# A change to a kernel

A Trainium2 kernel in raw Bass. Each change is traced through the code before it is run; then its result is given, and at the end why.

## The inputs

From the reference program:

~~~python
D_MODEL = 1024
BATCH = 1
SEQ = 128
DEPTH = 1
DEC_BATCH = 1
DEC_SEQ = 512
PAST_LEN = 256
GRID_W = 64
D_ATTN = D_MODEL // 2
HEAD_DIM = 64
N_HEADS_A = D_ATTN // HEAD_DIM
WIN_ROWS = 8
WIN_COLS = 16
D_POOL = D_MODEL // 4
POOL_WINDOWS = (2, 4, 8, 16)
POOL_GROUP_DIM = D_POOL // len(POOL_WINDOWS)
D_CONV = D_MODEL // 4
CONV_WIDTH = 31
D_MIX = D_ATTN + D_POOL + D_CONV
D_IN = 3 * D_ATTN + D_POOL + 2 * D_CONV
N_EXPERTS = 16
N_GROUPS = 4
EXPERTS_PER_GROUP = N_EXPERTS // N_GROUPS
TOP_K = 2
D_FF = 512
EPS = 1e-6
kernel_name = "hybrid_natten_pool_conformer_moe_diffusion_step"
_drawn_inputs = setup_inputs
def setup_inputs(seed: int = 0) -> dict:
    key = jax.random.key(seed)
    ks = jax.random.split(key, 32)
    def nrm(k, shape, s):
        return jax.random.normal(k, shape, jnp.float32) * s
    return {
        "x_prompt": nrm(ks[0], (BATCH, SEQ, D_MODEL), 1.0),
        "x_sample": nrm(ks[1], (DEC_BATCH, DEC_SEQ, D_MODEL), 1.0),
        "cache_k": nrm(ks[2], (DEC_BATCH, DEPTH, PAST_LEN, N_HEADS_A, HEAD_DIM), 1.0),
        "cache_v": nrm(ks[3], (DEC_BATCH, DEPTH, PAST_LEN, N_HEADS_A, HEAD_DIM), 1.0),
        "c": nrm(ks[4], (DEC_BATCH, D_MODEL), 1.0),
        "c_ctx": nrm(ks[5], (D_MODEL,), 1.0),
        "w_ada": nrm(ks[6], (DEPTH, D_MODEL, 6 * D_MODEL), 0.5 * D_MODEL ** -0.5),
        "b_ada": nrm(ks[7], (DEPTH, 6 * D_MODEL), 0.02),
        "norm1_g": 1.0 + nrm(ks[8], (DEPTH, D_MODEL), 0.1),
        "norm2_g": 1.0 + nrm(ks[9], (DEPTH, D_MODEL), 0.1),
        "w_in": nrm(ks[10], (DEPTH, D_MODEL, D_IN), D_MODEL ** -0.5),
        "w_out": nrm(ks[11], (DEPTH, D_MIX, D_MODEL), D_MIX ** -0.5),
        "rpb": nrm(ks[12], (DEPTH, N_HEADS_A, 2 * WIN_ROWS - 1, 2 * WIN_COLS - 1), 0.1),
        "pool_w": nrm(ks[13], (DEPTH, len(POOL_WINDOWS), POOL_GROUP_DIM, POOL_GROUP_DIM), POOL_GROUP_DIM ** -0.5),
        "pool_scale": 1.0 + nrm(ks[14], (DEPTH, D_POOL), 0.1),
        "conv_w": nrm(ks[15], (DEPTH, CONV_WIDTH, D_CONV), CONV_WIDTH ** -0.5),
        "conv_b": nrm(ks[16], (DEPTH, D_CONV), 0.02),
        "conv_ln_g": 1.0 + nrm(ks[17], (DEPTH, D_CONV), 0.1),
        "conv_ln_b": nrm(ks[18], (DEPTH, D_CONV), 0.02),
        "conv_pw_w": nrm(ks[19], (DEPTH, D_CONV, D_CONV), D_CONV ** -0.5),
        "conv_pw_b": nrm(ks[20], (DEPTH, D_CONV), 0.02),
        "w_router": nrm(ks[21], (D_MODEL, N_EXPERTS), D_MODEL ** -0.5),
        "b_router": nrm(ks[22], (N_EXPERTS,), 0.01),
        "moe_w_gate": nrm(ks[23], (DEPTH, N_EXPERTS, D_MODEL, D_FF), D_MODEL ** -0.5),
        "moe_w_up": nrm(ks[24], (DEPTH, N_EXPERTS, D_MODEL, D_FF), D_MODEL ** -0.5),
        "moe_w_down": nrm(ks[25], (DEPTH, N_EXPERTS, D_FF, D_MODEL), D_FF ** -0.5),
        "final_g": 1.0 + nrm(ks[26], (D_MODEL,), 0.1),
    }
def setup_inputs(seed=0):
    import zlib
    import numpy as np
    out = dict(_drawn_inputs(seed))
    spreads = {}
    factors = {'cache_k': 3.01,
     'rpb': 8.0,
     'pool_scale': 2.688,
     'conv_b': 6.061,
     'conv_ln_g': 2.879,
     'conv_ln_b': 6.258,
     'conv_pw_b': 8.0}
    for name, (base, spread) in spreads.items():
        noise = np.random.default_rng([zlib.crc32(name.encode()), seed]).standard_normal(out[name].shape)
        drawn = base * np.exp(spread * noise) if base else spread * noise
        out[name] = __import__('jax').numpy.asarray(drawn.astype(out[name].dtype))
    for name, factor in factors.items():
        out[name] = (out[name] * factor).astype(out[name].dtype)
    return out
~~~

## The kernel

This version passes the check below. Parts that the changes do not touch are left out, as marked.

~~~python
from contextlib import ExitStack
import numpy as np
import concourse.bass as bass
from concourse import mybir
from concourse.alu_op_type import AluOpType as ALU
ACT = mybir.ActivationFunctionType
F32 = mybir.dt.float32
U32 = mybir.dt.uint32
I32 = mybir.dt.int32
AX = mybir.AxisListType
P = 128
D = 1024
KD = D // P
NCTX = 128
NLAT = 512
NTOK = NLAT + NCTX
TT = NTOK // P
# ... lines 18 to 25 left out
FC = DFF // P
TAPS = 31
HALO = TAPS // 2
EPS = 1e-6
NEG = -1e30
PADP = 8
LP = NLAT + 2 * PADP + NCTX + 2 * PADP
LC = NLAT + 2 * HALO + NCTX + 2 * HALO
CTXP = NLAT + 2 * PADP
CTXC = NLAT + 2 * HALO
NACC = LC - 2 * HALO
# ... lines 37 to 53 left out
CW = [("ident", P), ("tri", P), ("ones", P), ("iota", P), ("tok", TT), ("tie", 16),
# ... lines 55 to 61 left out
VR2 = [("norm2_g", 8), ("pool_scale", 2), ("conv_b", 2), ("conv_ln_g", 2), ("conv_ln_b", 2), ("conv_pw_b", 2)]
# ... lines 63 to 68 left out
for _n, _w in VR2:
    VO[_n] = (_o, _w)
    _o += _w
NCW = _o
def shape_constants():
# ... lines 74 to 77 left out
    put("ident", np.eye(P))
# ... lines 79 to 93 left out
    put("cols2", 0.0)
    put("fold", p[:, None] % 32 == np.arange(16)[None, :])
    put("thr", P * np.arange(8)[None, :])
    gq, qc = p // 64, p % 64 // 8
    k = np.arange(256)
    gk, kc = k // 64, k % 64 // 8
    m = np.zeros((P, 3, 256))
    for v, t in enumerate((0, 1, 3)):
        qcol = (2 * t + gq) * 8 + qc
        kcol = (2 * t - 1 + gk) * 8 + kc
        cs = np.clip(qcol - WC // 2, 0, COLS - WC)
        ok = (kcol[None] >= cs[:, None]) & (kcol[None] < cs[:, None] + WC) & (kcol[None] >= 0) & (kcol[None] < COLS)
        m[:, v] = np.where(ok, 0.0, NEG)
    put("mask", m.reshape(P, 768))
    return c
# ... lines 109 to 118 stand in the diff
    plan += [(("ck", i), "A") for i in range(2)]
    plan += [(("k", m), "A") for m in range(4)] + [(("kc",), "A"), (("adT", 6), "A"), (("ada", 7), "A")]
    plan += [(("mu",), "D"), (("muc",), "D")]
    plan += [(("v", m), "A") for m in range(2)] + [(("var",), "D"), (("varc",), "D")]
    plan += [(("v", m), "A") for m in range(2, 4)] + [(("vc",), "A"), (("adT", 7), "A"), (("ada", 8), "A")]
    plan += [(("ko",), "A"), (("pl", 0), "A"), (("pl", 1), "A"), (("plc",), "A"), (("adT", 8), "A")]
    for j in range(STEPS):
        scores = [(("S", 2 * j + u), "A") for u in range(2) if j < PAIRS]
        turned = [(("PT", 2 * j - 2 + u), "A") for u in range(2) if 1 <= j < PAIRS + 1]
        others = [(key, "D" if key[0] in ("Sc", "wo") else "A") for key in BESIDE.get(j, ())]
        plan += turned + scores + others if evacuation or j >= PAIRS else scores + turned + others
        if j >= 5 and j % 4 == 1:
            plan.append((("R", j // 4 - 1), "D"))
    plan += [(("PTc", 0), "A"), (("PTc", 1), "A"), (("wo", 0, 1), "D"), (("wo", 1, 0), "D"), (("aT", 4), "A")]
    for i in range(1, TT + LAG):
        if 1 < i < TT:
            plan.append((("wo", i, 0), "D"))
        if i >= LAG:
            plan += [(("hT", i - LAG, 0), "A"), (("hT", i - LAG, 1), "A")]
        if i < TT:
            plan.append((("wo", i, 1), "D"))
        if i >= TT:
            plan += [(("lgT", i - TT), "A"), (("lg", i - TT), "A")]
    plan += [(("rank",), "D"), (("first", 0), "D"), (("first", 1), "D"), (("table",), "D")]
    return plan
LAG = 2
PAIRS = 2 * H
STEPS = PAIRS + 3
BESIDE = {0: [("pw", 0)], 1: [("pw", 1)], 2: [("pwc",)], 3: [("ada", 9)], 4: [("adT", 9)], 7: [("ada", 10)],
          8: [("adT", 10)], 11: [("ada", 11)], 12: [("adT", 11)], 15: [("modT",)],
          PAIRS + 1: [("Sc", 0), ("Sc", 1)], PAIRS + 2: [("wo", 0, 0)]}
# ... lines 150 to 156 stand in the diff
ASIDE.update({("R", t): 6 + (t + 1) % 2 for t in range(4)})
BANK = {key: ASIDE.get(key, n % RING) for key, n in NTH.items()}
PRIOR = {key: next((k for k, _ in reversed(PLAN[:n]) if BANK[k] == BANK[key]), None) for key, n in NTH.items()}
# ... lines 160 to 169 stand in the diff
BEFORE = [max([p for p in range(n) if SLOT[p] == SLOT[n]], default=None) for n in range(NLOAD)]
EVEN = SLOT[-3:]
EVEN_BASE = [SLOT.count(s) for s in EVEN]
def build(nc, t):
    ctx = ExitStack()
    def sb(name, shape, dt=F32):
        return ctx.enter_context(nc.sbuf_tensor(name, shape, dt))
    def sem(name):
        return ctx.enter_context(nc.semaphore(name))
    bank = [ctx.enter_context(nc.psum_tensor(f"bank{i}", [P, 512], F32)) for i in range(8)]
    slots = sb("slots", [P, 3, 4096])
    x = sb("x", [P, TT, D])
    ra = sb("ra", [P, KD * NTOK])
    rb = sb("rb", [P, 16984])
    rc = sb("rc", [P, KD * NTOK])
    re = sb("re", [P, 5440])
    cst = sb("cst", [P, CWID])
    vecT = sb("vecT", [P, NVEC])
    cwT = sb("cwT", [P, NCW])
    cond = sb("cond", [P, KD, 32])
    adr = sb("adr", [P, P])
    mod = sb("mod", [P, 6, 2, KD])
# ... lines 192 to 205 left out
    def V(name):
        return (vecT if name in dict(VR) else cwT)[:, VO[name][0]:VO[name][0] + VO[name][1]]
    ident = K("ident")
# ... lines 209 to 232 left out
    before = rb[:, 13568 + 10 * NT:13568 + 10 * NT + (TT + 1) * NE]
    up, s1, s2 = (rc[:, i * 2 * LP:(i + 1) * 2 * LP].rearrange("p (m n) -> p m n", m=2) for i in range(3))
    mT = rc[:, :].rearrange("p (k n) -> p k n", k=KD)
    xn = re[:, 0:2048].rearrange("p (b n) -> p b n", b=2)
    junk = re[:, 2048:3072]
    junk2 = ra[:, 4096:5120]
    e0, e1, e2, e3 = 2 * LC, 2 * LC + 2 * NTOK, 2 * LC + 2 * NTOK + 2 * NACC, 2 * LC + 4 * NTOK + 2 * NACC
    yc = re[:, 0:e0].rearrange("p (m n) -> p m n", m=2)
    sg = re[:, e0:e1].rearrange("p (m n) -> p m n", m=2)
    acc = re[:, e1:e2].rearrange("p (m n) -> p m n", m=2)
    df = re[:, e2:e3].rearrange("p (m n) -> p m n", m=2)
    rs = re[:, 0:NTOK]
    mrow = re[0:64, 5312:5440]
    vrow, cwrow, rprow = re[:, 5000:5128], re[:, 5128:5256], re[:, 5256:5304]
    h2T = re[:, 0:5120].rearrange("p (k n) -> p k n", k=KD)
    xg = rc[:, 0:2048].rearrange("p (b n) -> p b n", b=2)
    xt = rc[:, 2048:4096].rearrange("p (b k n) -> p b k n", b=2, k=KD)
    hid = rc[:, 4096:5120].rearrange("p (b n) -> p b n", b=2)
    yo = re[:, 0:2048].rearrange("p (b n) -> p b n", b=2)
    gs = re[:, 2048:3072].rearrange("p (b n) -> p b n", b=2)
    hidT = re[:, 3072:4096].rearrange("p (b n) -> p b n", b=2)
    wset = [[slots[:, s, :] for s in EVEN], [odd[:, q, :] for q in range(3)]]
    fy = slots[:, :, :].rearrange("p a b -> p (a b)")[:, 0:2 * TT * D].rearrange("p (c k n) -> p c k n", c=TT, k=2)
    xg2 = ra[0:EXTRA, 3072:4096]
    xt2 = ra[:, 4096:4352].rearrange("p (k n) -> p k n", k=KD)
    gs2, hid2, hidT2, yo2 = ra[:, 4352:4480], ra[:, 4480:4608], ra[:, 4608:4736], ra[:, 4736:4992]
# ... lines 259 to 265 stand in the diff
        ssq2_ready ms2_ready sqrt2_ready hn_ready h2_ready h2_last tiles_hot rows_hot route_ready ridx_ready oi_ready
        xt_full xt_evac_a xt_evac_d gu_full silu_done hid_done hidT_full hidT_evac_a hidT_evac_d y_full y_evac_a y_evac_d bcend_in
        diag_ready sum_ready x2_ready ssq3_ready ms3_ready sqrt3_ready rms3_ready out_ready out_done
        more_in more_xt more_xt_evac more_silu more_hid more_hidT_evac more_y more_y_evac more_out
# ... lines 270 to 275 stand in the diff
    y_out = [sem(f"y_out{i}") for i in range(2)]
    fy_in = [sem(f"fy_in{i}") for i in range(TT)]
    def chained(eng, name):
        n = [0]
        def link(ins):
            n[0] += 1
            ins.then_inc(S[name], 1)
            eng.wait_ge(S[name], n[0])
        return link
    def filled(eng, *key):
        eng.wait_ge(S["psum_full"], NTH[key] + 1)
        return bank[BANK[key]]
    def emptied(eng, *key):
        eng.wait_ge(S["evac_a" if WHO[key] == "A" else "evac_d"], TURN[key])
# ... lines 290 to 321 left out
        return {P: 1, 96: 6, 64: 2}[cap(n)]
    def stored(b, n):
        return 16 * sum(pieces(m) for m in range(b, min(n, NE), 2))
    def y_stored(i, b):
        if isinstance(i, int):
            return stored(b, 2 * i + b) + 16 * max(0, i - NE // 2)
        return i * 16 + (stored(b, NE) - 16 * (NE // 2))
    block = ctx.enter_context(nc.Block())
    @block.sync
    def _(sp):
        sp.dma_start(cst[:, 0:P], t["consts"][:, 0:P]).then_inc(S["cst_in"], 16)
        for n, (key, _) in enumerate(LOADS):
            for i in range(TT) if n == 0 else ():
                if i < 4:
# ... lines 336 to 342 stand in the diff
                sp.dma_start(wr, t["w_router"].rearrange("(k p) n -> p k n", p=P)).then_inc(S["small_in"], 16)
                sp.dma_start(br, t["b_router"].rearrange("(a n) -> a n", a=1).to_broadcast([P, NE])).then_inc(S["small_in"], 16)
            if n == 7:
                sp.dma_start(ckr[:, :, :], t["cache_k"][0, 0].rearrange("(j p) h e -> p j (h e)", p=P)).then_inc(S["cachek_in"], 16)
                for j in range(2):
                    sp.dma_start(vc[:, j, :, 0:DH], t["cache_v"][0, 0, j * P:(j + 1) * P]).then_inc(S["cachev_in"], 16)
# ... lines 349 to 354 stand in the diff
                src = t["w_in"][0].rearrange("(k p) n -> p k n", p=P)[:, :, 512 * j:min(512 * j + 512, 2304)]
            else:
                src = t["w_out"][0].rearrange("(k p) n -> p k n", p=P)[:, 4 * j:4 * j + 4, :]
            if n == 13:
                sp.wait_ge(S["zeros_ready"], 1)
                sp.dma_start(t["yd"][NE * P:BIG * P, :].rearrange("(q p) n -> p q n", p=P),
                             cuts[11].unsqueeze(1).to_broadcast([P, MAXOV + 1, D])).then_inc(S["zeros_out"], 16)
                for c in (96, 64):
                    at_q = [q for q in range(NE) if CAP[q] == c]
                    rest = t["yd"][at_q[0] * P:(at_q[-1] + 1) * P, :].rearrange("(q p) n -> p q n", p=P)[c:P]
                    sp.dma_start(rest, cuts[11][0:P - c, :].unsqueeze(1).to_broadcast([P - c, len(at_q), D])).then_inc(
                        S["zeros_out"], 16)
            k, w = src.shape[1], src.shape[2]
# ... lines 368 to 374 stand in the diff
            if q < 2:
                return t["moe_w_gate" if q == 0 else "moe_w_up"][0, e].rearrange("(p k) n -> p (k n)", k=KD)
            return t["moe_w_down"][0, e].rearrange("(k p) n -> p k n", p=P)
        def load(b, q, e):
            s = w_odd[q] if b else w_slot[EVEN[q]]
            dst = wset[b][q] if q < 2 else wset[b][q].rearrange("p (k n) -> p k n", k=FC)
            sp.dma_start(dst, expert(q, e)).then_inc(s, 16)
        for q in range(3):
            sp.wait_ge(S["psum_full"], NTH[LOADS[NLOAD - 3 + q][1]] + 1)
            load(0, q, 0)
            if q == 0:
                emptied(sp, "aT", 4)
                for r in range(3):
                    load(1, r, 1)
# ... lines 389 to 422 left out
        def load_more(b, tile, n):
            at_n = slice(n + 1, n + 2) if isinstance(n, int) else bass.ds(n + 1, 1)
# ... lines 425 to 460 left out
    def _(act):
        link = chained(act, "act_chain")
        sc = nc.scalar
        def evac(out, in_, func=ACT.Copy, last=True, **kw):
            ins = sc.activation(out, in_, func, **kw)
            if last:
                ins.then_inc(S["evac_a"], 1)
        o = 0
        for name, rows in VR:
            src = t[name]
            if len(src.shape) == 2:
                src = src[0]
            act.dma_start(vrow[o:o + rows, :], src.rearrange("(a p) -> a p", p=P)).then_inc(S["vec_in"], 16)
            o += rows
        def xT(i):
            b = filled(act, "xT", i, 0)
# ... lines 477 to 489 left out
        square(0)
        emptied(act, "vec")
        act.wait_ge(S["cond_zero"], 1)
        sc.activation(cond[:, :, 0], V("c_ctx"), ACT.Silu)
        sc.activation(cond[:, :, 1], V("c"), ACT.Silu).then_inc(S["cond_ready"], 1)
        root(0)
        root(1)
        square(2)
        root(2)
        xT(0)
        square(4)
        root(3)
        root(4)
        xT(1)
# ... lines 504 to 521 stand in the diff
        for m in range(4):
            b = filled(act, "pa", m)
            dst = up[:, m, PADP:PADP + NLAT] if m < 2 else yc[:, m - 2, HALO:HALO + NLAT]
            evac(group(dst), ungroup(b[:, :]))
        b = filled(act, "pac")
        four = b[:, :].rearrange("p (m n) -> p m n", m=4)
        evac(up[:, :, CTXP + PADP:CTXP + PADP + NCTX], four[:, 0:2], last=False)
        evac(yc[:, :, CTXC + HALO:CTXC + HALO + NCTX], four[:, 2:4])
        ada(4)
        for m in range(2):
            b = filled(act, "g", m)
            evac(group(sg[:, m, 0:NLAT]), ungroup(b[:, :]), ACT.Sigmoid)
        b = filled(act, "gc")
        evac(sg[:, :, NLAT:NTOK], b[:, 0:256].rearrange("p (m n) -> p m n", m=2), ACT.Sigmoid)
        adT(4)
        ada(5)
# ... lines 538 to 542 left out
        adT(5)
        ada(6)
# ... lines 545 to 555 left out
        adT(6)
        ada(7)
        act.wait_ge(S["ones_ready"], 1)
        def swish():
            act.wait_ge(S["yn_ready"], 1)
            for m in range(2):
                for dst, src in ((sg[:, m, 0:NLAT], acc[:, m, 0:NLAT]),
                                 (sg[:, m, NLAT:NTOK], acc[:, m, CTXC:CTXC + NCTX])):
                    ins = sc.activation(dst, src, ACT.Silu, scale=V("conv_ln_g")[:, m:m + 1], bias=V("conv_ln_b")[:, m:m + 1])
            ins.then_inc(S["act_ready"], 1)
        emptied(act, "muc")
        sc.activation(sg[:, :, 0:NLAT], acc[:, :, 0:NLAT], ACT.Square)
        sc.activation(sg[:, :, NLAT:NTOK], acc[:, :, CTXC:CTXC + NCTX], ACT.Square).then_inc(S["sq_ready"], 1)
        for j in range(4):
            b = filled(act, "v", j)
            evac(vl[:, j, :, 0:DH], b[:, :].rearrange("p (h e) -> p h e", h=H))
            if j == 2:
                emptied(act, "varc")
# ... lines 574 to 577 left out
        adT(7)
        ada(8)
# ... lines 580 to 588 left out
        adT(8)
# ... lines 590 to 600 left out
        beside = {"pw": pw, "pwc": pwc, "ada": ada, "adT": adT, "modT": modT}
# ... lines 602 to 605 left out
        for j in range(STEPS):
# ... lines 607 to 616 left out
            for key in BESIDE.get(j, ()):
                if key[0] in beside:
                    beside[key[0]](*key[1:])
        for j in range(2):
            emptied(act, "Sc", j)
# ... lines 622 to 626 left out
        def rms2(i):
            emptied(act, "wo", i, 1)
# ... lines 629 to 696 left out
    def _(dve):
        link = chained(dve, "dve_chain")
        v = nc.vector
        def evac(out, in_):
            v.tensor_copy(out, in_).then_inc(S["evac_d"], 1)
        b = filled(dve, "vec")
        evac(vecT[:, :], b[:, 0:NVEC])
        def xT(i):
            b = filled(dve, "xT", i, 1)
# ... lines 706 to 719 left out
            dve.wait_ge(S["sqrt_ready"], i + 1)
            link(v.reciprocal(ss[:, 2, i:i + 1], ss[:, 1, i:i + 1]))
            v.tensor_scalar(xn[:, i % 2, :], x[:, i, :], ss[:, 2, i:i + 1], None, ALU.mult).then_inc(S["xn_ready"], 1)
        mean_of(0)
        mean_of(1)
        scaled(0)
        scaled(1)
        mean_of(2)
        mean_of(3)
        xT(0)
        scaled(2)
        mean_of(4)
        xT(1)
        scaled(3)
        xT(2)
# ... lines 735 to 751 stand in the diff
        link(v.tensor_tensor(yc[:, :, CTXC + HALO:CTXC + HALO + NCTX], yc[:, :, CTXC + HALO:CTXC + HALO + NCTX],
                             sg[:, :, NLAT:NTOK], ALU.mult))
        for m in range(2):
            v.tensor_scalar(acc[:, m, :], yc[:, m, 0:NACC], cwT[:, m:m + 1], V("conv_b")[:, m:m + 1],
                            ALU.mult, ALU.add).then_inc(S["tap_done"], 1)
        with dve.Fori(1, TAPS) as k:
            for m in range(2):
                dve.wait_ge(S["tap_done"], k * 2 + (m - 1))
                v.scalar_tensor_tensor(acc[:, m, :], yc[:, m, bass.ds(k, NACC)], cwT[:, bass.ds(k * 2 + m, 1)],
                                       acc[:, m, :], ALU.mult, ALU.add).then_inc(S["tap_done"], 1)
        dve.wait_ge(S["tap_done"], 2 * TAPS)
        for key, a, w in (("mu", 0, NLAT), ("muc", CTXC, NCTX)):
            b = filled(dve, key)
            for m in range(2):
# ... lines 766 to 783 left out
        def spread(tile):
            emptied(dve, "S", 8 * tile + 7)
# ... lines 786 to 793 left out
        def weigh(tile):
# ... lines 795 to 797 left out
            emptied(dve, "R", tile)
# ... lines 799 to 809 left out
        def add_mixed(i, hf):
            if (i, hf) == (0, 0):
                dve.wait_ge(S["bc_in"], 16 * 4)
            b = filled(dve, "wo", i, hf)
            cols = slice(512 * hf, 512 * hf + 512)
# ... lines 815 to 817 left out
        for j in range(STEPS):
# ... lines 819 to 825 left out
            for key in BESIDE.get(j, ()):
# ... lines 827 to 832 left out
        for i in range(TT):
# ... lines 834 to 845 left out
            if i == 4:
                dve.wait_ge(S["bc2_in"], 16 * 2)
# ... lines 848 to 857 left out
        dve.wait_ge(S["small_in"], 16 * 3)
        dve.wait_ge(S["rest_in"], 16)
# ... lines 860 to 881 left out
        emptied(dve, "lg", 0)
# ... lines 883 to 886 left out
        emptied(dve, "lg", 1)
# ... lines 888 to 900 left out
        def pick(dst, vals):
# ... lines 902 to 904 left out
            link(v.tensor_reduce(dst, w, AX.X, ALU.add))
        q10 = pb_[:, 0:160].rearrange("p (q k i) -> p q k i", q=16, k=2)
        ex, rk, ofs, jt, row, til, ov, tt_, sl = (q10[:, q] for q in range(9))
        room = re[:, 4096:5120]
# ... lines 909 to 915 left out
        emptied(dve, "rank")
# ... lines 917 to 1017 left out
        v.tensor_tensor(diag, ident.unsqueeze(1).unsqueeze(1).to_broadcast([P, 2, TT, P]),
                        wts[:, :, :].unsqueeze(3).to_broadcast([P, 2, TT, P]), ALU.mult).then_inc(S["diag_ready"], 1)
        b = filled(dve, "table")
# ... lines 1021 to 1027 left out
        def tiles(i, b):
# ... lines 1029 to 1032 left out
            for cols in {P: (slice(0, 256), slice(256, 512)), 96: (slice(0, 256), slice(256, 384)),
                         64: (slice(0, 128), slice(128, 256))}[c]:
# ... lines 1035 to 1061 left out
        for c in range(TT):
            if c >= 1:
                mean_square(c - 1)
            for hf in range(2):
                dve.wait_ge(S["sum_ready"], 2 * c + hf + 1)
                cols = slice(512 * hf, 512 * hf + 512)
# ... lines 1068 to 1077 left out
    def _(pool):
# ... lines 1079 to 1082 left out
        pool.dma_start(rprow[0:120, 0:31], t["rpb"][0].rearrange("h a b -> (h a) b")).then_inc(S["rpb_in"], 16)
        pool.dma_start(cwrow[0:2 * TAPS, :], t["conv_w"][0].rearrange("k (m p) -> (k m) p", p=P)).then_inc(S["cw_in"], 16)
        for name, rows in VR2:
            src = t[name]
            if len(src.shape) == 2:
                src = src[0]
            o = VO[name][0]
            pool.dma_start(cwrow[o:o + rows, :], src.rearrange("(a p) -> a p", p=P)).then_inc(S["cw_in"], 16)
        g.memset(poolw[:, :, :], 0.0).then_inc(S["rpad_ready"], 1)
        g.memset(vp[:, :, DH:DH + 1], 1.0).then_inc(S["ones_ready"], 1)
        g.memset(rc[:, 0:2 * LP], 0.0).then_inc(S["pads_ready"], 1)
        g.memset(cuts[11], 0.0).then_inc(S["zeros_ready"], 1)
        pool.wait_ge(S["rpad_ready"], 1)
        for q in range(4):
            a, m = 64 * (q % 2), q // 2
# ... lines 1098 to 1107 stand in the diff
            ins = g.tensor_tensor(m, m, both(V("b_ada")[:, 8 * vec + a:8 * vec + a + n]), ALU.add)
            if vec in (1, 4):
                link(ins)
                link(g.tensor_scalar(m, m, 1.0, None, ALU.add))
# ... lines 1112 to 1120 stand in the diff
        pool.wait_ge(S["rpad_out"], 16)
        rp = t["rpad"].rearrange("(h a) w -> h a w", h=H)
        flat = t["rwin"].rearrange("q h a w -> (q h a w)")
        pool.wait_ge(S["zeros_ready"], 1)
        pool.dma_start(flat[0:8].unsqueeze(0), cuts[11][0:1, 0:8]).then_inc(S["rwin_out"], 16)
        pool.dma_start(flat[8 + 16384:24576].rearrange("(a b) -> a b", a=8), cuts[11][0:8, 0:1023]).then_inc(S["rwin_out"], 16)
        for qr in range(ROWS):
            pool.dma_start(flat[8 + 2048 * qr:8 + 2048 * qr + 2048].rearrange("(h a w) -> h a w", h=H, a=8),
                           rp[:, 7 - qr:15 - qr, 0:32]).then_inc(S["rwin_out"], 16)
        pool.wait_ge(S["rwin_out"], 16 * (ROWS + 2))
        for gq in range(2):
            for qc in range(GC):
                a = 15 - 8 * gq - qc
                pool.dma_start(cuts[8][64 * gq + 8 * qc:64 * gq + 8 * qc + 8, :],
                               flat[a:a + 16384].rearrange("(q n) -> q n", q=ROWS)).then_inc(S["raw_in"], 16)
        emptied(pool, "pac")
        seg = ((PADP, 0, NLAT), (CTXP + PADP, NLAT, NCTX))
        def mean(src, m, half):
            p = slice(64 * half, 64 * half + 64)
            for a, b, w in seg:
                link(g.tensor_scalar(df[p, m, b:b + w], src[p, m, a:a + w], K("invw")[p, m:m + 1], None, ALU.mult))
        pool.wait_ge(S["rest_in"], 16)
# ... lines 1143 to 1156 left out
        modulation(2)
        modulation(3)
        emptied(pool, "vc")
        pool.dma_start(t["new_v"][0, 0], vp[:, :, 0:DH]).then_inc(S["vcache_out"], 16)
        emptied(pool, "ko")
        pool.dma_start(t["new_k"][0, 0].rearrange("n h e -> n (h e)"), at).then_inc(S["kcache_out"], 16)
        def row(vec, who):
            r = (2 * vec + who) * KD
            return t["modr"][r:r + KD, :].rearrange("a b -> (a b)").unsqueeze(0).to_broadcast([P, D])
        pool.wait_ge(S["raw_in"], 16 * 16)
        for s in range(2 * PAIRS):
# ... lines 1168 to 1175 left out
            if s == 11:
                modulation(4)
            if s == 27:
                modulation(5)
        emptied(pool, "modT")
        pool.dma_start(t["modr"], mrow).then_inc(S["mrow_out"], 16)
        pool.wait_ge(S["mrow_out"], 16)
        for q, (vec, who) in enumerate(((0, 1), (0, 0), (2, 1), (1, 1))):
            pool.dma_start(bc[:, q, :], row(vec, who)).then_inc(S["bc_in"], 16)
        emptied(pool, "aT", 4)
        for q, vec in enumerate((2, 1)):
            pool.dma_start(bc2[:, q, :], row(vec, 0)).then_inc(S["bc2_in"], 16)
# ... lines 1188 to 1195 left out
        for q, src in enumerate((row(3, 1), row(3, 0), t["final_g"].rearrange("(a n) -> a n", a=1).to_broadcast([P, D]))):
            pool.dma_start(bc[:, q, :], src).then_inc(S["bcend_in"], 16)
        pool.wait_ge(h2_out[0], 16 * 3)
        pool.wait_ge(h2_out[1], 16 * 2)
        def gather(b, tile):
            c, at_n = P, bass.ds(tile, 1)
            if isinstance(tile, int):
                c, at_n = cap(tile), slice(place(tile), place(tile) + 1)
# ... lines 1204 to 1208 left out
        for b in range(2):
            emptied(pool, "first", b)
            g.indirect_dma_start(xg[:, b, :], None, t["h2d"],
                                 bass.IndirectOffsetOnAxis(ap=ridx[:, b:b + 1], axis=0)).then_inc(xg_in[b], 16)
        emptied(pool, "table")
# ... lines 1214 to 1233 left out
    def _(pe):
        mm = nc.tensor.matmul
        def take(*key):
            if PRIOR[key] is not None:
                emptied(pe, *PRIOR[key])
            return bank[BANK[key]]
        def give(ins):
            ins.then_inc(S["psum_full"], 1)
        def slot(*key):
            n = LOADNO[key]
            pe.wait_ge(w_slot[SLOT[n]], 16 * SLOT[:n + 1].count(SLOT[n]))
            return slots[:, SLOT[n], :]
        def transposes(key, tiles):
            b = take(*key)
            for q, ap in enumerate(tiles):
                ins = nc.tensor.transpose(b[:, q * P:(q + 1) * P], ap, ident)
            give(ins)
        pe.wait_ge(S["vec_in"], 16 * len(VR))
        pe.wait_ge(S["cst_in"], 16)
        b = take("vec")
# ... lines 1254 to 1259 stand in the diff
            for k in range(KD):
                for q in range(4):
                    ins = mm(b[32 * q:32 * q + 32, 0:P], cond[:, k, :], w[:, k, q * P:(q + 1) * P],
                             start=k == 0, stop=k == KD - 1)
            give(ins)
        def keep_warm(n):
            for _ in range(n):
                mm(bank[7][:, 0:P], ident, ident, start=True, stop=True)
        def adT(j):
            emptied(pe, "ada", j)
            b = take("adT", j)
            give(nc.tensor.transpose(b[:, 0:P], adr[:, :], ident))
        for i in range(TT):
            pe.wait_ge(S["xn_ready"], i + 1)
            for hf in range(2):
# ... lines 1275 to 1286 stand in the diff
            for m in range(n):
                b = bank[BANK[latent, m]] if begun else take(latent, m)
                for k in range(begun, KD):
                    if begun and m == 0:
                        pe.wait_ge(S["h_ready"], k + 1)
                    ins = mm(b[:, :], w[:, k, m * P:(m + 1) * P], hT[:, k, 0:NLAT], start=k == 0, stop=k == KD - 1)
                give(ins)
            b = take(prompt)
            for m in range(n):
                for k in range(KD):
                    ins = mm(b[:, m * P:(m + 1) * P], w[:, k, m * P:(m + 1) * P], hT[:, k, NLAT:NTOK],
                             start=k == 0, stop=k == KD - 1)
            give(ins)
# ... lines 1300 to 1322 stand in the diff
        ada(5)
        project(0, "q", "qc")
        adT(5)
        ada(6)
        pe.wait_ge(S["cachek_in"], 16)
        for i in range(2):
            transposes(("ck", i), [ckr[:, i, q * P:(q + 1) * P] for q in range(4)])
        project(1, "k", "kc")
        adT(6)
        ada(7)
        def channel_sums(key, pieces):
            b = take(key)
            for m, ap in enumerate(pieces):
                ins = mm(b[:, 0:ap.shape[1]], K("ones"), ap, start=m == 0, stop=m == 1)
            give(ins)
        pe.wait_ge(S["rest_in"], 16)
# ... lines 1339 to 1341 left out
        w = slot("in", 2).rearrange("p (k n) -> p k n", k=KD)
        pe.wait_ge(S["h0_ready"], 1)
        for j in range(5):
            b = take("v", j) if j < 4 else take("vc")
# ... lines 1346 to 1348 left out
            give(ins)
# ... lines 1350 to 1353 left out
        adT(7)
        ada(8)
        transposes(("ko",), [kpT[:, m, :] for m in range(4)])
        pe.wait_ge(S["df_ready"], 1)
        pe.wait_ge(S["poolw_in"], 16 * 4)
        pe.wait_ge(S["small_in"], 16 * 3)
        for m in range(2):
            b = take("pl", m)
            give(mm(b[:, :], poolw[:, m, :], df[:, m, 0:NLAT], start=True, stop=True))
        b = take("plc")
        for m in range(2):
            ins = mm(b[:, m * P:(m + 1) * P], poolw[:, m, :], df[:, m, NLAT:NTOK], start=True, stop=True)
        give(ins)
        adT(8)
        def pw(m):
            pe.wait_ge(S["act_ready"], 1)
            b = take("pw", m)
            for k in range(2):
                ins = mm(b[:, :], pww[:, k, m * P:(m + 1) * P], sg[:, k, 0:NLAT], start=k == 0, stop=k == 1)
            give(ins)
        def pwc():
            b = take("pwc")
            for m in range(2):
                for k in range(2):
                    ins = mm(b[:, m * P:(m + 1) * P], pww[:, k, m * P:(m + 1) * P], sg[:, k, NLAT:NTOK],
# ... lines 1379 to 1385 stand in the diff
            b = take("Sc", j)
            for q in range(4):
                p = slice(64 * j, 64 * j + 64)
                ins = mm(b[:, q * P:(q + 1) * P], qT[p, q, NLAT:NTOK], kpT[p, q, :], start=True, stop=True)
            give(ins)
        wo = []
        def project_out(i, hf):
            if not wo:
                wo.extend(slot("out", j).rearrange("p (k n) -> p k n", k=4) for j in range(2))
            b = take("wo", i, hf)
            for k in (4, 5, 6, 7, 0, 1, 2, 3):
                if (i, hf, k) == (0, 0, 0):
                    pe.wait_ge(S["mixed_ready"], 4)
                if (i, hf, k) == (4, 0, 0):
                    emptied(pe, "aT", 4)
                ins = mm(b[:, :], mT[:, k, i * P:(i + 1) * P], wo[k // 4][:, k % 4, 512 * hf:512 * hf + 512],
                         start=k == 4, stop=k == 3)
            give(ins)
        beside = {"pw": pw, "pwc": pwc, "ada": ada, "adT": adT, "modT": modT, "Sc": prompt_scores, "wo": project_out}
# ... lines 1405 to 1407 left out
        def score(pair):
            tile, m = pair // 4, pair % 4
            rows = [slice(64 * u, 64 * u + 64) for u in range(2)]
            b = [take("S", 2 * pair + u) for u in range(2)]
# ... lines 1412 to 1414 left out
            for u, p in enumerate(rows):
                give(mm(b[u][:, 256:512], qT[p, m, tile * P:(tile + 1) * P], kcT[p, m, :],
                        start=True, stop=True))
        def values(pair):
            tile, m = pair // 4, pair % 4
            if m == 0 and tile >= 1:
                emptied(pe, "R", tile - 1)
            for u in range(2):
                emptied(pe, "PT", 2 * pair + u)
# ... lines 1424 to 1430 left out
        emptied(pe, "k", 3)
        pe.wait_ge(S["cachev_in"], 32)
        for j in range(STEPS):
            if j < PAIRS:
                score(j)
            else:
                for key in BESIDE.get(j, ()):
# ... lines 1438 to 1440 left out
            for s in (2 * j - 2, 2 * j - 1) if 1 <= j < PAIRS + 1 else ():
                emptied(pe, "S", s)
                transposes(("PT", s), [pr[:, s % 4, q * P:(q + 1) * P] for q in range(4)])
            if j < PAIRS:
                for key in BESIDE.get(j, ()):
# ... lines 1446 to 1455 left out
        for j in range(2):
            emptied(pe, "PTc", j)
            if j == 0:
                emptied(pe, "R", 3)
# ... lines 1460 to 1467 left out
        def logits(last):
            b = take("lgT", last)
            for k in range(KD):
                for q in (k % 4,) if last else range(4):
                    tok = slice((TT - 1) * P, TT * P) if last else slice(q * P, (q + 1) * P)
                    ins = mm(b[32 * q:32 * q + 32, 0:P], wrb[:, k * NE:k * NE + 32], h2T[:, k, tok],
                             start=k < 4 if last else k == 0, stop=k >= 4 if last else k == KD - 1)
            give(ins)
            emptied(pe, "lgT", last)
            b = take("lg", last)
            if last:
                give(mm(b[:, 0:NE], adr[:, :], K("fold"), start=True, stop=True))
            else:
                give(nc.tensor.transpose(b[:, 0:P], adr[:, :], ident))
        for i in range(1, TT + LAG):
# ... lines 1483 to 1494 left out
            if i >= TT:
                keep_warm(6)
                emptied(pe, "hT", c, 1)
# ... lines 1498 to 1502 left out
        b = take("rank")
# ... lines 1504 to 1508 left out
        give(ins)
        keep_warm(4)
        pe.wait_ge(S["tiles_hot"], 1)
        for e in range(2):
            b = take("first", e)
# ... lines 1514 to 1516 left out
            give(ins)
        keep_warm(12)
        emptied(pe, "first", 1)
        def table():
            b = take("table")
# ... lines 1522 to 1526 left out
            give(ins)
        def xT(i, b, hf):
# ... lines 1529 to 1533 left out
            for q in range(4):
                ins = nc.tensor.transpose(bank[hf][:, q * P:q * P + c], xg[0:c, b, 4 * hf + q:D:KD], ident[0:c, 0:c])
            ins.then_inc(S["xt_full"], 1)
        def weights(i, b, q):
            if b:
                pe.wait_ge(w_odd[q], i * 16 + 16)
            else:
                pe.wait_ge(w_slot[EVEN[q]], i * 16 + 16 * (EVEN_BASE[q] + 1))
# ... lines 1542 to 1590 left out
        def tiles(i, b):
# ... lines 1592 to 1597 left out
            if wide:
                pe.wait_ge(S["more_in"], 16)
                for q in range(KD):
                    ins = nc.tensor.transpose(bank[0][:, EXTRA * q:EXTRA * q + EXTRA], xg2[:, q:D:KD],
                                              ident[0:EXTRA, 0:EXTRA])
# ... lines 1603 to 1625 left out
            if turn(i, b) == 0:
                table()
            if wide:
                pe.wait_ge(S["more_silu"], 1)
            xT(i + b, 1 - b, 0)
# ... lines 1631 to 1634 left out
            for hf in range(2):
                pe.wait_ge(S["hid_done"], i * 4 + (2 * b + hf + 1))
                for n, f in enumerate({P: ((0, 1), (2, 3)), 96: ((0, 1), (2,)), 64: ((0,), (1,))}[c][hf]):
                    ins = nc.tensor.transpose(bank[6 + hf][:, n * P:(n + 1) * P], hid[:, b, f * P:(f + 1) * P], ident)
                if wide and hf == 1:
                    pe.wait_ge(S["more_hid"], 1)
                    ins = nc.tensor.transpose(bank[7][:, 256:384], hid2, ident)
                ins.then_inc(S["hidT_full"], 1)
            xT(i + b, 1 - b, 1)
            wd = weights(i, b, 2)
            if turn(i, b) == 0:
                emptied(pe, "table")
# ... lines 1647 to 1664 left out
        for hf in range(2):
            xT(0, 0, hf)
# ... lines 1667 to 1680 left out
_INS = ["x_prompt", "x_sample", "cache_k", "cache_v", "c", "c_ctx", "w_ada", "b_ada", "norm1_g", "norm2_g", "w_in",
# ... lines 1682 to 1686 left out
def kernel(**inputs):
# ... lines 1688 to 1692 left out
    for name in _INS + ["consts"]:
        a = shape_constants() if name == "consts" else _np.ascontiguousarray(inputs[name])
        arrays[f"in_{name}"] = a
        t[name] = nc.dram_tensor(f"in_{name}", a.shape, F32, kind="ExternalInput").ap()
    for name, shape in _OUTS:
        t[name] = nc.dram_tensor(f"out_{name}", shape, F32, kind="ExternalOutput").ap()
    for name, shape in _SCRATCH:
        t[name] = nc.dram_tensor(f"scratch_{name}", shape, F32, kind="Internal").ap()
# ... lines 1701 to 1703 left out
~~~

## The check

Each version is built for the chip and then run in the instruction-level simulator with its race detector on. The run must end, and the outputs must be finite and agree with the reference within bounds. A version can fail by a data race, a semaphore race, a deadlock, NaN or inf, wrong values, a read of memory that it has not written, or a refusal by the build. The simulator fills memory that was never written with NaN and refuses most reads of bytes that still belong to an earlier tile.

## Change 1, to the kernel above

~~~diff
--- before.py
+++ after.py
@@ -109,10 +109,10 @@
 def fill_plan(evacuation):
     plan = [(("vec",), "D")]
     turned = [(("xT", i, h), "AD"[h]) for i in range(TT) for h in range(2)]
-    plan += turned[0:6] + [(("ada", 0), "A")] + turned[6:] + [(("adT", 0), "A"), (("ada", 2), "A"), (("adT", 2), "A")]
+    plan += turned[0:6] + [(("ada", 0), "A")] + turned[6:8] + [(("adT", 0), "A")] + turned[8:]
+    for j in (1, 2, 3):
+        plan += [(("ada", j), "A"), (("adT", j), "A")]
     plan += [(("cw",), "D")]
-    for j in (1, 3):
-        plan += [(("ada", j), "A"), (("adT", j), "A")]
     plan += [(("pa", m), "A") for m in range(4)] + [(("pac",), "A"), (("ada", 4), "A")]
     plan += [(("g", m), "A") for m in range(2)] + [(("gc",), "A"), (("adT", 4), "A"), (("ada", 5), "A")]
     plan += [(("q", m), "A") for m in range(4)] + [(("qc",), "A"), (("adT", 5), "A"), (("ada", 6), "A")]
@@ -150,7 +150,8 @@
 PLAN = fill_plan(False)
 TAKEN = fill_plan(True)
 NTH = {key: n for n, (key, _) in enumerate(PLAN)}
-ASIDE = {("table",): 5, ("ada", 1): 6, ("adT", 1): 7, ("ada", 3): 6, ("adT", 3): 7}
+ASIDE = {("table",): 5, ("cw",): 6}
+ASIDE.update({(kind, j): n for j in (1, 2, 3) for kind, n in (("ada", 6), ("adT", 7))})
 ASIDE.update({("S", u): u % 4 for u in range(2 * PAIRS)})
 ASIDE.update({("PT", u): 4 + u % 2 for u in range(2 * PAIRS)})
 ASIDE.update({key: 6 + (j + 1) // 4 % 2 if j > 2 else 7 for j in BESIDE if j < PAIRS for key in BESIDE[j]})
@@ -160,10 +161,10 @@
 WHO = {key: who for key, who in PLAN}
 TURN = {key: sum(1 for k, w in TAKEN[:n + 1] if w == who) for n, (key, who) in enumerate(TAKEN)}
 LAST = {3: ("pac",), 4: ("gc",), 0: ("qc",), 1: ("kc",), 2: ("vc",)}
-ORDER = [("ada", 0), ("ada", 2), ("in", 3), ("ada", 1), ("ada", 3), ("in", 4), ("ada", 4), ("ada", 5), ("in", 0),
+ORDER = [("ada", 0), ("in", 3), ("ada", 1), ("ada", 2), ("ada", 3), ("in", 4), ("ada", 4), ("ada", 5), ("in", 0),
          ("ada", 6), ("in", 1), ("in", 2), ("ada", 7), ("ada", 8), ("ada", 9), ("ada", 10), ("ada", 11), ("out", 0),
          ("out", 1)]
-SLOT = [0, 1, 2, 0, 1, 0, 1, 2, 1, 0, 2, 1, 0, 2, 1, 0, 2, 1, 0]
+SLOT = [0, 2, 1, 0, 1, 0, 1, 2, 1, 0, 2, 1, 0, 2, 1, 0, 2, 1, 0]
 LOADS = [(key, key if key[0] == "ada" else LAST[key[1]] if key[0] == "in" else ("wo", TT - 1, 1)) for key in ORDER]
 LOADNO = {key: n for n, (key, _) in enumerate(LOADS)}
 NLOAD = len(LOADS)
@@ -259,7 +260,7 @@
     diag = rb[:, 14336:14336 + 2 * TT * P].rearrange("p (k c n) -> p k c n", k=2, c=TT)
     pa_, pb_ = ra[:, 4096:4416], ra[:, 4416:4736]
     rw = re[:, 5120:5440]
-    S = {n: sem(n) for n in """cst_in rest_in w3_in vec_in cw_in small_in poolw_in cachek_in cachev_in rpb_in rpad_out rwin_out raw_in bc_in bc2_in
+    S = {n: sem(n) for n in """cst_in rest_in w3_in w3_next vec_in cw_in small_in poolw_in cachek_in cachev_in rpb_in rpad_out rwin_out raw_in bc_in bc2_in
         psum_full evac_a evac_d cond_zero cond_ready ssq_ready ms_ready sqrt_ready xn_ready mod_ready h_ready h0_ready
         pads_ready rpad_ready ones_ready tap_done df_ready sq_ready sd_ready yn_ready
         act_ready bm_ready smax_done pv_done spread_ready mixed_ready o_free expc_done mrow_out kcache_out vcache_out
@@ -270,6 +271,7 @@
         zeros_ready zeros_out moe_stored over_stored gi_seen xg_seen gi_ready dve_chain pool_chain act_chain""".split()}
     w_slot = [sem(f"w_slot{i}") for i in range(3)]
     w_odd = [sem(f"w_odd{i}") for i in range(3)]
+    shift_in = [sem(f"shift_in{i}") for i in range(2)]
     x_in = [sem(f"x_in{i}") for i in range(TT)]
     h2_out = [sem(f"h2_out{i}") for i in range(2)]
     xg_in = [sem(f"xg_in{i}") for i in range(2)]
@@ -336,7 +338,7 @@
                     sp.dma_start(x[:, i, :], t["x_sample"][0, i * P:(i + 1) * P]).then_inc(x_in[i], 16)
                 else:
                     sp.dma_start(x[:, 4, :], t["x_prompt"][0]).then_inc(x_in[4], 16)
-            if n == 3:
+            if n == 5:
                 sp.dma_start(cst[:, P:], t["consts"][:, P:]).then_inc(S["rest_in"], 16)
             if n == 6:
                 sp.dma_start(pww[:, :, :], t["conv_pw_w"][0].rearrange("(k p) n -> p k n", p=P)).then_inc(S["small_in"], 16)
@@ -349,6 +351,17 @@
             if BEFORE[n] is not None:
                 sp.wait_ge(S["psum_full"], NTH[LOADS[BEFORE[n]][1]] + 1)
             kind, j = key
+            if kind == "ada" and j < 4:
+                src = t["w_ada"][0].rearrange("(k p) (v n) -> p k v n", p=P, v=6)[:, :, 0:2, 256 * j:256 * j + 256]
+                dst = slots[:, SLOT[n], :].rearrange("p (k v n) -> p k v n", k=KD, v=2)
+                sp.dma_start(dst[:, :, 0, :], src[:, :, 0, :]).then_inc(shift_in[j % 2], 16)
+                sp.dma_start(dst[:, :, 1, :], src[:, :, 1, :]).then_inc(w_slot[SLOT[n]], 16)
+                if j in (1, 2):
+                    ks = slice(2, 4) if j == 1 else slice(4, KD)
+                    src = t["w_in"][0].rearrange("(k p) n -> p k n", p=P)[:, ks, 512 * 3:512 * 4]
+                    dst = slots[:, SLOT[1], :].rearrange("p (k n) -> p k n", k=KD)[:, ks]
+                    sp.dma_start(dst, src).then_inc(S["w3_next"] if j == 1 else w_slot[SLOT[1]], 16)
+                continue
             if kind == "ada":
                 src = t["w_ada"][0].rearrange("(k p) n -> p k n", p=P)[:, :, 512 * j:512 * j + 512]
             elif kind == "in":
@@ -368,7 +381,6 @@
             if key == ("in", 3):
                 dst = slots[:, SLOT[n], :].rearrange("p (k n) -> p k n", k=KD)
                 sp.dma_start(dst[:, 0:2], src[:, 0:2]).then_inc(S["w3_in"], 16)
-                sp.dma_start(dst[:, 2:KD], src[:, 2:KD]).then_inc(w_slot[SLOT[n]], 16)
                 continue
             sp.dma_start(slots[:, SLOT[n], 0:k * w].rearrange("p (k n) -> p k n", k=k), src).then_inc(w_slot[SLOT[n]], 16)
         def expert(q, e):
@@ -504,18 +516,21 @@
         xT(2)
         def ada(j):
             if j:
-                filled(act, "adT", {2: 0, 1: 2, 3: 1}.get(j, j - 1))
+                filled(act, "adT", j - 1)
             b = filled(act, "ada", j)
             evac(adr[:, :], b[:, 0:P])
         def adT(j):
             b = filled(act, "adT", j)
+            if j < 4:
+                evac(mod[:, 0:2, :, 2 * j:2 * j + 2], b[:, 0:P].rearrange("p (v k s) -> p v s k", v=2, k=2)[:, :, 0:2, :])
+                return
             evac(mod[:, j // 2, :, 4 * (j % 2):4 * (j % 2) + 4],
                  b[:, 0:P].rearrange("p (q s) -> p s q", q=4)[:, 0:2, :])
         ada(0)
         xT(3)
+        adT(0)
         xT(4)
-        adT(0)
-        for j in (2, 1, 3):
+        for j in (1, 2, 3):
             ada(j)
             adT(j)
         act.wait_ge(S["pads_ready"], 2)
@@ -735,17 +750,17 @@
         scaled(4)
         xT(3)
         xT(4)
-        b = filled(dve, "cw")
-        evac(cwT[:, :], b[:, 0:NCW])
         emptied(dve, "xT", TT - 1, 0)
         emptied(dve, "xT", TT - 1, 1)
         for k in range(KD):
-            if k % 4 == 0:
-                dve.wait_ge(S["mod_ready"], k // 2 + 2)
+            if k % 2 == 0:
+                dve.wait_ge(S["mod_ready"], k + 2)
             for s, (a, n) in ((1, (0, NLAT)), (0, (NLAT, NTOK))):
                 ins = v.tensor_scalar(hT[:, k, a:n], hT[:, k, a:n], mod[:, 1, s, k:k + 1], mod[:, 0, s, k:k + 1],
                                       ALU.mult, ALU.add)
             ins.then_inc(S["h_ready"], 1)
+        b = filled(dve, "cw")
+        evac(cwT[:, :], b[:, 0:NCW])
         emptied(dve, "cw")
         emptied(dve, "gc")
         link(v.tensor_tensor(yc[:, :, HALO:HALO + NLAT], yc[:, :, HALO:HALO + NLAT], sg[:, :, 0:NLAT], ALU.mult))
@@ -1098,10 +1113,8 @@
             pool.dma_start(poolw[a:a + 64, m, a:a + 64], t["pool_w"][0, q]).then_inc(S["poolw_in"], 16)
         pool.wait_ge(S["rpb_in"], 16)
         pool.dma_start(t["rpad"], rprow[0:120, :]).then_inc(S["rpad_out"], 16)
-        filled(pool, "xT", TT - 1, 1)
-        g.memset(re[:, 0:e0], 0.0).then_inc(S["pads_ready"], 1)
         def modulation(vec, a=0, n=KD):
-            emptied(pool, "adT", 2 * vec + (a + n) // 4 - 1)
+            emptied(pool, "adT", a // 2 if vec < 2 else 2 * vec + 1)
             m = mod[:, vec, :, a:a + n]
             def both(rows):
                 return rows.unsqueeze(1).to_broadcast([P, 2, n])
@@ -1112,9 +1125,12 @@
                 ins = g.tensor_tensor(m, m, both(V("norm1_g" if vec == 1 else "norm2_g")[:, a:a + n]), ALU.mult)
             ins.then_inc(S["mod_ready"], 1)
         pool.wait_ge(S["evac_d"], 1)
-        for a in (0, 4):
-            modulation(0, a, 4)
-            modulation(1, a, 4)
+        for a in range(0, KD, 2):
+            modulation(0, a, 2)
+            modulation(1, a, 2)
+            if a == 0:
+                filled(pool, "xT", TT - 1, 1)
+                g.memset(re[:, 0:e0], 0.0).then_inc(S["pads_ready"], 1)
         pool.wait_ge(S["h_ready"], KD)
         g.tensor_copy(hT0[:, :, 0:64], hT[:, :, NLAT - 64:NLAT])
         g.tensor_copy(hT0[:, :, 64:128], hT[:, :, 0:64]).then_inc(S["h0_ready"], 1)
@@ -1254,6 +1270,8 @@
         give(nc.tensor.transpose(b[:, 0:NVEC], vrow[0:NVEC, :], ident[0:NVEC, 0:NVEC]))
         def ada(j):
             w = slot("ada", j).rearrange("p (k n) -> p k n", k=KD)
+            if j < 4:
+                pe.wait_ge(shift_in[j % 2], 16 * (j // 2 + 1))
             if j == 0:
                 pe.wait_ge(S["cond_ready"], 1)
             b = take("ada", j)
@@ -1275,12 +1293,8 @@
                 transposes(("xT", i, hf), [xn[:, i % 2, (4 * hf + q) * P:(4 * hf + q + 1) * P] for q in range(4)])
             if i == 2:
                 ada(0)
-        adT(0)
-        ada(2)
-        adT(2)
-        pe.wait_ge(S["cw_in"], 16 * (len(VR2) + 1))
-        b = take("cw")
-        give(nc.tensor.transpose(b[:, 0:NCW], cwrow[0:NCW, :], ident[0:NCW, 0:NCW]))
+            if i == 3:
+                adT(0)
         def project(load, latent, prompt, width=512, begun=0):
             w = slot("in", load)[:, 0:KD * width].rearrange("p (k n) -> p k n", k=KD)
             n = width // P
@@ -1300,23 +1314,27 @@
         w3 = slots[:, SLOT[LOADNO["in", 3]], :].rearrange("p (k n) -> p k n", k=KD)
         pe.wait_ge(S["w3_in"], 16)
         keep_warm(10)
-        emptied(pe, "cw")
-        emptied(pe, "adT", 2)
+        emptied(pe, "adT", 0)
+        emptied(pe, "xT", TT - 1, 0)
+        emptied(pe, "xT", TT - 1, 1)
         def begin(k, ms):
             pe.wait_ge(S["h_ready"], k + 1)
             for m in ms:
                 mm(bank[BANK["pa", m]][:, :], w3[:, k, m * P:(m + 1) * P], hT[:, k, 0:NLAT], start=k == 0, stop=False)
-        begin(0, range(4))
-        begin(1, range(4))
-        ada(1)
-        slot("in", 3)
-        begin(2, range(4))
-        adT(1)
-        ada(3)
-        begin(3, range(2))
-        adT(3)
-        begin(3, range(2, 4))
-        project(3, "pa", "pac", begun=4)
+        for j in range(1, 4):
+            if j == 2:
+                pe.wait_ge(S["w3_next"], 16)
+            if j == 3:
+                slot("in", 3)
+            begin(2 * j - 2, range(4))
+            ada(j)
+            begin(2 * j - 1, range(2))
+            adT(j)
+            begin(2 * j - 1, range(2, 4))
+        pe.wait_ge(S["cw_in"], 16 * (len(VR2) + 1))
+        b = take("cw")
+        give(nc.tensor.transpose(b[:, 0:NCW], cwrow[0:NCW, :], ident[0:NCW, 0:NCW]))
+        project(3, "pa", "pac", begun=6)
         ada(4)
         project(4, "g", "gc", 256)
         adT(4)
@@ -1379,7 +1397,7 @@
                              start=k == 0, stop=k == 1)
             give(ins)
         def modT():
-            pe.wait_ge(S["mod_ready"], 8)
+            pe.wait_ge(S["mod_ready"], 12)
             b = take("modT")
             give(nc.tensor.transpose(b[0:64, 0:P], mod[:, 2:6, :, :].rearrange("p v s k -> p (v s k)"), ident))
         def prompt_scores(j):
~~~

### Trace

1. The diff, in order.
- `fill_plan`: `adT 0` moves between xT3 and xT4, the order becomes ada/adT 1, 2, 3, then `cw`.
- `ASIDE`: `cw` and ada 1–3 in bank 6, adT 1–3 in bank 7.
- `ORDER`/`SLOT`: ada0, in3, ada1, ada2, ada3, in4 in slots 0, 2, 1, 0, 1, 0.
- New semaphores `w3_next` and `shift_in[0..1]`.
- SP: rest of the constants at n == 5; ada 0–3 loaded as two strips of 256 columns; in3 split in three pieces.
- ACT: `adT(j)` for j < 4 writes two vectors by two columns of `mod`; order xT(3), adT(0), xT(4).
- DVE: `mod_ready` thresholds per pair, `cw` evacuated after the h loop.
- Pool: four pairs of modulation, the `re` memset moved after the first pair.
- PE: `shift_in` wait, new order, begun=6; `modT` waits for 12.

2. Plan numbers. New: vec 0, xT0–2 1–6, ada0 7, xT3 8–9, adT0 10, xT4 11–12, ada1 13, adT1 14, ada2 15, adT2 16, ada3 17, adT3 18, cw 19, pa 20–23, pac 24. Before, pa also began at 20, so later ring positions stay. RING is left out; the old code kept pa open beside banks 6 and 7, which fits 6: pa in banks 2–5. Their earlier tenants are xT(3,0), xT(3,1), adT0, xT(4,0). Does `begin` wait for all four? It skips `take`, but `emptied(pe, "adT", 0)` and both `xT` 4 waits cover every evacuation through n = 12 on both engines, since TURN is cumulative. Closed whatever RING is.

3. Does each engine follow the plan? PE gives vec, xT0–2, ada0 (i == 2), xT3, adT0 (i == 3), xT4, then ada/adT 1, 2, 3, cw, pa: 0 to 24 in order. ACT empties xT(0), xT(1), xT(2), ada0, xT(3), adT0, xT(4), ada1, adT1 and so on, as TAKEN has it. DVE empties vec, xT 0–4, cw. All three agree.

4. Banks 6 and 7. ada1 and adT1 have no prior; ada2 waits for ada1 emptied, adT2 for adT1, and cw for ada3. `keep_warm(10)` writes bank 7 before adT1 on the same engine, and matmuls complete in program order. No reader is on bank 7 then. The next plan entry in bank 6 has cw as PRIOR and waits for it. No bank conflict.

5. Loads. ada j < 4: `src[:, :, 0, :]` is [128, 8, 256] and `dst[:, :, 0, :]` of (k=8, v=2, n=256) is [128, 8, 256]; 8·2·256 = 4096 fills the slot. `shift_in[j % 2]` is waited at 16·(j//2+1): 16, 16, 32, 32. Could two loads share one semaphore in flight? The Trainium skill's DMA page warns of exactly that. n=3 (ada2, slot 0) waits for psum_full of ada0, which PE gives only after its waits of 16; n=4 (ada3, slot 1) waits for ada1 likewise. One at a time on `shift_in` and on `w_slot[0]`, `w_slot[1]`.

6. in3 in slot 2. Pieces: k 0–1 on `w3_in`, k 2–3 on `w3_next` (issued with ada1), k 4–7 on `w_slot[2]` (issued with ada2). PE: j=1 begins k 0, 1 after `w3_in`; j=2 waits `w3_next` 16, begins 2, 3; j=3 calls `slot("in", 3)`, 16·SLOT[:2].count(2) = 16, begins 4, 5. `project` with begun=6 does k 6, 7, stop at 7. Every k occurs once, after its piece. Slot 2 is next loaded at n=7 behind `pac`. Counts per slot over the list are unchanged, so EVEN_BASE holds.

7. Values of `mod`. The 512 columns are v·256 + n, so q = 2v + kk, and the transpose puts condition s of q at column 32q + s. `"p (v k s) -> p v s k"` with s = 32, cut to 0:2, gives [128, 2, 2, 2], and the target `mod[:, 0:2, :, 2j:2j+2]` has the same shape. Column 256j + 128kk is feature block 2j + kk. Right for shift and scale alike.

8. Modulation counts. Pool runs a = 0, 2, 4, 6, waiting for adT 0, 1, 2, 3, and makes 2 increments each. DVE waits k+2 at k = 0, 2, 4, 6: 2, 4, 6, 8. For vec ≥ 2, `2 * vec + 1` equals the old 2·vec + 2 − 1. The total is 8 + 4 = 12, which `modT` awaits. Does ACT overwrite columns in use? adT(j) writes only 2j, 2j+1, disjoint from those being read. `adr` is reused only after `filled(act, "adT", j - 1)`.

9. Deadlock. h_ready 1–2 need adT0, which PE gives before `begin(0)`. begin(2), begin(3) need adT1, given in j=1; begin(4), begin(5) need adT2, given in j=2; project's k 6, 7 need adT3, given in j=3. DVE leaves its h loop after adT3 and then takes cw, which PE gives before `project`; PE's `cw` waits only for ada3 emptied and for Pool's early DMAs. SP's n=3 and n=4 waits, on ada0 and ada1, precede the rest DMA; none of that chain needs `rest_in`. No cycle.

10. The moved memset of `re[:, 0:1400]` still waits for xT(4,1) full, so `xn` has been read by PE; ACT writes `yc` after `pads_ready` 2, beyond its adT loop. It holds up only Pool's later pairs. Closed.

11. cw arrives later. Who reads `cwrow` bytes (re 5128–5256) too late? `df` covers 4020–5300 and is written by Pool after `emptied(pool, "pac")`; pac follows cw on PE, so the transpose has read them. `cwT` readers: DVE's taps keep `emptied(dve, "cw")`. Pool's `norm2_g` in modulation(4) used to be ordered by `h_ready` 8, which no longer follows cw. It still follows `emptied(pool, "vc")`, which ACT signals after `emptied(act, "muc")`, a DVE count later than cw. ACT's `conv_ln` scale follows `yn_ready`. Other readers stand in left-out lines.

12. SP's small loads at n == 6 now follow ada2 full instead of the old ada1 full, earlier than cw. The target `wr` is in left-out lines; it must live until the router, so it cannot lie under `cwrow`, which `df` overwrites. The rest constants only move later, and their printed readers wait on `rest_in`.

13. Weighing. The riskiest new access is Pool's read of `norm2_g` from `cwT` now that `h_ready` no longer covers it; `emptied(pool, "vc")` behind `emptied(act, "muc")` closes it. The direct writes into pa's banks close by the three `emptied` waits. No fault follows from the printed lines, so the version should pass; the remainder is left-out readers of `cwT` and of `mod_ready`.

Verdict before the run: it passes the check (chance of passing: 87 in 100).

### Result

The version passed the check. It also gave the right result on a Trainium2 chip.

## Why change 1 passed

A near version failed with a semaphore race:

~~~text
SemaphoreRace: PE (I-3261) waits for semaphore $102 w3_in >= 16, which can be met by SP (I-60) (incremented it to 16) and also by SP (I-63) (incremented it to 32): on hardware the wait may pass after either.
~~~

From that version to this one:

~~~diff
--- before.py
+++ after.py
@@ -261,5 +261,5 @@
     pa_, pb_ = ra[:, 4096:4416], ra[:, 4416:4736]
     rw = re[:, 5120:5440]
-    S = {n: sem(n) for n in """cst_in rest_in w3_in shift_in vec_in cw_in small_in poolw_in cachek_in cachev_in rpb_in rpad_out rwin_out raw_in bc_in bc2_in
+    S = {n: sem(n) for n in """cst_in rest_in w3_in w3_next vec_in cw_in small_in poolw_in cachek_in cachev_in rpb_in rpad_out rwin_out raw_in bc_in bc2_in
         psum_full evac_a evac_d cond_zero cond_ready ssq_ready ms_ready sqrt_ready xn_ready mod_ready h_ready h0_ready
         pads_ready rpad_ready ones_ready tap_done df_ready sq_ready sd_ready yn_ready
@@ -272,4 +272,5 @@
     w_slot = [sem(f"w_slot{i}") for i in range(3)]
     w_odd = [sem(f"w_odd{i}") for i in range(3)]
+    shift_in = [sem(f"shift_in{i}") for i in range(2)]
     x_in = [sem(f"x_in{i}") for i in range(TT)]
     h2_out = [sem(f"h2_out{i}") for i in range(2)]
@@ -354,5 +355,5 @@
                 src = t["w_ada"][0].rearrange("(k p) (v n) -> p k v n", p=P, v=6)[:, :, 0:2, 256 * j:256 * j + 256]
                 dst = slots[:, SLOT[n], :].rearrange("p (k v n) -> p k v n", k=KD, v=2)
-                sp.dma_start(dst[:, :, 0, :], src[:, :, 0, :]).then_inc(S["shift_in"], 16)
+                sp.dma_start(dst[:, :, 0, :], src[:, :, 0, :]).then_inc(shift_in[j % 2], 16)
                 sp.dma_start(dst[:, :, 1, :], src[:, :, 1, :]).then_inc(w_slot[SLOT[n]], 16)
                 if j in (1, 2):
@@ -360,5 +361,5 @@
                     src = t["w_in"][0].rearrange("(k p) n -> p k n", p=P)[:, ks, 512 * 3:512 * 4]
                     dst = slots[:, SLOT[1], :].rearrange("p (k n) -> p k n", k=KD)[:, ks]
-                    sp.dma_start(dst, src).then_inc(S["w3_in"] if j == 1 else w_slot[SLOT[1]], 16)
+                    sp.dma_start(dst, src).then_inc(S["w3_next"] if j == 1 else w_slot[SLOT[1]], 16)
                 continue
             if kind == "ada":
@@ -1271,5 +1272,5 @@
             w = slot("ada", j).rearrange("p (k n) -> p k n", k=KD)
             if j < 4:
-                pe.wait_ge(S["shift_in"], 16 * (j + 1))
+                pe.wait_ge(shift_in[j % 2], 16 * (j // 2 + 1))
             if j == 0:
                 pe.wait_ge(S["cond_ready"], 1)
@@ -1323,5 +1324,5 @@
         for j in range(1, 4):
             if j == 2:
-                pe.wait_ge(S["w3_in"], 32)
+                pe.wait_ge(S["w3_next"], 16)
             if j == 3:
                 slot("in", 3)
~~~

The easiest place to break is the split of weight loads into several DMAs that are in flight together, each awaited on its own. The version gives each awaited piece a semaphore that no concurrent DMA raises. The first `in` 3 piece raises `w3_in`, the second `sp.dma_start(dst, src).then_inc(S["w3_next"] if j == 1 else w_slot[SLOT[1]], 16)`, the third `w_slot[2]`. The shift strips alternate: `then_inc(shift_in[j % 2], 16)`, awaited by `pe.wait_ge(shift_in[j % 2], 16 * (j // 2 + 1))`. The loads of ada 2 and ada 3 start only after `psum_full` shows ada 0 and ada 1 done, so each `shift_in` has one load in flight.

In the near version both early `in` 3 pieces raised `w3_in`. Nothing orders the second piece's increments after PE's wait for 16 or after the first piece's increments, so the message says that this wait "can be met by SP (I-60)" and also by I-63, which makes it 32. The differing lines are `w3_next` with its wait of 16. The single `shift_in` was split as well; the message does not name it, though ada 0 and ada 1 could likewise be in flight together.

The rule comes from the message, and the skill's DMA page agrees: one semaphore per in-flight slot.

The trace in hindsight. The forecast was right. Steps 5 and 6 decided it: they find one load at a time on each `shift_in` and separate semaphores for the three `in` 3 pieces.

Step 9 holds. The `cw` transpose's own waits are `cw_in`, raised by Pool's early DMAs, and ada 3 emptied; the `h_ready` waits that PE passes before it in `begin`, up to k = 5, are traced in the same step and need adT 2, given earlier, so no cycle arises.

Step 2 rested on the left-out RING, and its "Closed whatever RING is" claims too much: a RING of 7 or 8 would put an open `pa` accumulator in bank 6 or 7, which ada 1 to 3 and adT 1 to 3 use. Steps 11 and 12 rested on left-out readers of `cwT` and on the place of `wr`. The pass settles these for the simulator, and the chip run gave the right result.

To carry over. When a load is split into pieces that are awaited separately, check that no two pieces in flight together raise the same semaphore, and find the wait that keeps a reused semaphore to one load at a time.
